# A change to a kernel

A Trainium2 kernel in Tile for eight cores. Each change is traced through the code before it is run; then its result is given, and at the end why.

## The inputs

From the reference program:

~~~python
D_MODEL = 2048
BATCH = 1
SEQ = 256
DEPTH = 2
GRID_W = 64
CTX_LEN = 256
HEAD_DIM = 128
A_Q_HEADS = 8
A_KV_HEADS = 2
B_Q_HEADS = 8
B_KV_HEADS = 2
WINDOW = 128
ATTN_BLOCK = 128
ROPE_THETA = 10000.0
AXIS_DIM = HEAD_DIM // 2
Q_WIDTH = (A_Q_HEADS + B_Q_HEADS) * HEAD_DIM
KV_WIDTH = (A_KV_HEADS + B_KV_HEADS) * HEAD_DIM
ATTN_IN_WIDTH = Q_WIDTH + 2 * KV_WIDTH
HYENA_ORDER = 2
HYENA_IN_WIDTH = (HYENA_ORDER + 1) * D_MODEL
SHORT_CONV = 3
FILTER_EMB = 33
FILTER_HIDDEN = 64
DECAY_TARGET = 1e-2
FAST_DECAY_PCT = 0.3
SLOW_DECAY_PCT = 1.5
MAX_DECAY = math.log(DECAY_TARGET) / FAST_DECAY_PCT
MIN_DECAY = math.log(DECAY_TARGET) / SLOW_DECAY_PCT
D_FF = 4 * D_MODEL
N_MOD = 6
N_ATTN_LAYERS = (DEPTH + 1) // 2
N_HYENA_LAYERS = DEPTH // 2
EPS = 1e-6
kernel_name = 'hybrid_swa_axial_hyena_dit_block'
~~~

The reference program's inputs, by name, type and shape, before any split over the cores:

~~~text
x: bfloat16 [1, 256, 2048]
c: bfloat16 [1, 2048]
ctx: bfloat16 [1, 256, 2048]
c_ctx: bfloat16 [2048]
mod_w: bfloat16 [2, 2048, 12288]
mod_b: bfloat16 [2, 12288]
norm_mix_g: bfloat16 [2, 2048]
norm_mlp_g: bfloat16 [2, 2048]
attn_w_in: bfloat16 [1, 2048, 3072]
attn_w_out: bfloat16 [1, 2048, 2048]
attn_sink: bfloat16 [1, 8]
attn_q_norm: bfloat16 [1, 128]
attn_k_norm: bfloat16 [1, 128]
hy_w_in: bfloat16 [1, 2048, 6144]
hy_b_in: bfloat16 [1, 6144]
hy_conv_w: bfloat16 [1, 3, 6144]
hy_conv_b: bfloat16 [1, 6144]
hy_f_w1: bfloat16 [1, 33, 64]
hy_f_b1: bfloat16 [1, 64]
hy_f_freq1: bfloat16 [1, 64]
hy_f_w2: bfloat16 [1, 64, 64]
hy_f_b2: bfloat16 [1, 64]
hy_f_freq2: bfloat16 [1, 64]
hy_f_w3: bfloat16 [1, 64, 4096]
hy_skip: bfloat16 [1, 2, 2048]
hy_w_out: bfloat16 [1, 2048, 2048]
hy_b_out: bfloat16 [1, 2048]
mlp_w1: bfloat16 [2, 2048, 8192]
mlp_w2: bfloat16 [2, 8192, 2048]
final_g: bfloat16 [2048]
~~~

## The kernel

This version passes the check below. Parts that the changes do not touch are left out, as marked.

~~~python
import contextlib
import math
import ml_dtypes
import numpy as np
import concourse.bass as bass
from concourse import mybir
BF = mybir.dt.bfloat16
F32 = mybir.dt.float32
HF = mybir.dt.float16
ALU = mybir.AluOpType
ACTF = mybir.ActivationFunctionType
AX = mybir.AxisListType
# ... lines 13 to 33 left out
def _tables():
# ... lines 35 to 73 left out
    t["identf"] = np.eye(128, dtype=np.float32)
    return t
def kernel(tc, ins, outs):
    nc = tc.nc
    V, S, G, PE = nc.vector, nc.scalar, nc.gpsimd, nc.tensor
    tb = {k: nc.inline_tensor(v, name="tb_" + k) for k, v in _tables().items()}
    pid = nc.partition_id()
    kvid = pid // 2
    with contextlib.ExitStack() as es:
        cp = es.enter_context(tc.sbuf_pool(name="const", bufs=1))
# ... lines 84 to 90 stand in the diff
        gates = []
        late = []
        ORDER = mybir.DependencyInfo(mybir.DependencyClass.NoSync, mybir.DependencyReason.DATA)
        SYNC = mybir.DependencyInfo(mybir.DependencyClass.Sync, mybir.DependencyReason.DATA)
        def wtile(shape, dt=BF):
            wn[0] += 1
            return wp.tile(list(shape), dt, name=f"w{wn[0]}", tag="w", bufs=NW)
        def wload(dst, src):
            d = nc.sync.dma_start(out=dst, in_=src)
            if len(wdma) >= DEPTH:
                tc.add_manual_dep(d.ins, wdma[-DEPTH].ins.name, SYNC, reason="weight stream depth")
            while gates:
                tc.add_manual_dep(d.ins, gates.pop().ins.name, SYNC, reason="exchange before weights")
            wdma.append(d)
            for _ in range(2):
                if late:
                    o, i = late.pop(0)
                    e = nc.sync.dma_start(out=o, in_=i)
                    tc.add_manual_dep(e.ins, d.ins.name, ORDER, reason="tables between the weights")
            return d
        def wchunk(src3, a, b):
            t = wtile([128, a, b])
            wload(t[:], src3)
            return t
        def psum(tag, shape):
            return ps.tile(list(shape), F32, name=tag, tag=tag, bufs={"acc": 4, "mm": 2, "sm": 2}[tag])
        warm_src = cp.tile([128, 256], BF, name="warm_src")
        nc.vector.memset(warm_src[:], 0.0)
        def warm(n):
            pt = psum("mm", (128, 256))
            for _ in range(n):
                PE.matmul(pt[:], warm_src[:, 0:128], warm_src[:], start=True, stop=True)
        _n = [0]
        def tmp(shape, dt, tag, bufs=2):
            _n[0] += 1
            return wk.tile(list(shape), dt, name=f"{tag}_{_n[0]}", tag=tag, bufs=bufs)
        def mod_w_chunks(l, j):
            src = ins["mod_w"][l, :, bass.ds(pid * 256 + j * 2048, 256)].rearrange("(p k) c -> p k c", k=16)
            return [wchunk(src[:, h * 8 : h * 8 + 8, :], 8, 256) for h in range(2)]
        def half_chunks(ap):
            v = ap.rearrange("(r h p) c -> h p r c", h=2, p=128)
            return [wchunk(v[h], 8, 256) for h in range(2)]
        def w1_chunks(l, hs=(0, 1)):
            v = ins["mlp_w1"][l].rearrange("(r h p) c -> h p r c", h=2, p=128)
            return [[wchunk(v[h, :, 2 * i : 2 * i + 2, :], 2, 1024) for i in range(4)] for h in hs]
        def w2_chunks(l, ks=range(8)):
            v = ins["mlp_w2"][l].rearrange("(k p) c -> k p c", p=128)
            return [wchunk(v[i].unsqueeze(1), 1, 2048) for i in ks]
        ident = cp.tile([128, 128], BF, name="ident")
        crow = cp.tile([128, 2, 16], BF, name="crow")
        S.dma_start(out=crow[:, 0, :], in_=ins["c"][0, :].rearrange("(p k) -> p k", k=16))
        S.dma_start(out=crow[:, 1, :], in_=ins["c_ctx"][:].rearrange("(p k) -> p k", k=16))
        prow = cp.tile([64, 256], BF, name="prow")
        V.memset(prow[:], 0.0)
        def six(ap, n):
            return ap.rearrange("(j c) -> j c", j=n)
        S.dma_start(out=prow[0:6, :], in_=six(ins["mod_b"][0, :], 6)[:, bass.ds(pid * 256, 256)])
        S.dma_start(out=prow[6:12, :], in_=six(ins["mod_b"][1, :], 6)[:, bass.ds(pid * 256, 256)])
        S.dma_start(out=prow[12:14, :], in_=ins["norm_mix_g"][:, :])
        S.dma_start(out=prow[14:16, :], in_=ins["norm_mlp_g"][:, :])
        S.dma_start(out=ident[:], in_=tb["identb"][:, :])
        wm, xin = {}, {}
        def x_load(s, nm):
            for t in range(2):
                xin[s, t] = wtile([128, 2048])
                wload(xin[s, t][:], ins[nm][0, t * 128 : t * 128 + 128, :])
# ... lines 157 to 159 left out
        x_load(1, "ctx")
        per = cp.tile([128, 258], BF, name="per")
        ld(out=per[:], in_=tb["per"][bass.ds(pid, 1), :, :].rearrange("o p c -> (o p) c"))
        rope = cp.tile([128, 2, 2, 128], HF, name="rope")
        ld(out=rope[:], in_=tb["rope"][:, :, :, :])
# ... lines 165 to 180 stand in the diff
        V.memset(onesb[:], 1.0)
        mhalf = cp.tile([128, 4], F32, name="mhalf")
        V.memset(mhalf[:], -0.5)
        def rsqrt(out, ss, scale):
            n = out.shape[-1]
            a = tmp([128, 4], F32, "rsq_a")
            V.tensor_scalar(a[:, 0:n], ss, scale, EPS, op0=ALU.mult, op1=ALU.add)
            return G.tensor_tensor(out, a[:, 0:n], mhalf[:, 0:n], op=ALU.pow)
        prmT = cp.tile([128, 2, 64], F32, name="prmT")
        def param_cols(lo, hi):
            pp = psum("sm", (128, 2, 64))
            for h in range(2):
                PE.matmul(pp[:, h, 0:hi], prow[0:hi, h * 128 : h * 128 + 128], ident[0:hi, 0:hi], start=True, stop=True)
            V.tensor_copy(prmT[:, :, lo:hi], pp[:, :, lo:hi])
        mods = {}
        def do_mod(l, j, n=1, tag="sm"):
            mod_add(l, j, mod_mm(l, j, n, tag), n)
        def mod_mm(l, j, n=1, tag="sm"):
            ch = wm.pop((l, j))
            pm = psum(tag, (128, 2, 2))
            for h in range(2):
                for k in range(16):
                    PE.matmul(
                        pm[:, h, 0:n],
                        ch[k // 8][:, k % 8, h * 128 : h * 128 + 128],
                        cact[:, k, 0:n],
                        start=(k == 0),
                        stop=(k == 15),
                    )
            return pm
        def mod_add(l, j, pm, n=1):
            m = cp.tile([128, 2, 2], F32, name=f"mod{l}{j}")
            bias = prmT[:, :, l * 6 + j : l * 6 + j + 1]
            if n == 2:
                bias = bias.to_broadcast([128, 2, 2])
            V.tensor_tensor(m[:, :, 0:n], pm[:, :, 0:n], bias, op=ALU.add)
            mods[l, j] = m
        def exchange(dst, src, pattern, kind, stream):
            with tc.collective(replica_groups=RG, shared_outs=[dst[:]], sems=1, stream=stream) as cc:
                (rv,) = cc.sems
                inc = cc.remote_dma_broadcast_einops(dst[:], src, remote_sem=rv, **{kind: pattern})
                cc.wait_inc(rv, inc, acquire=[dst[:]])
                return cc.last_trigger
        def gather(dst, src, stream):
            return exchange(dst, src, "R p f -> S p R f", "repeat", stream)
        def recv(i, h):
            return wk.tile([128, 8, 256], BF, name=f"recv{i}{h}", tag=f"recv{i % 2}{h}", bufs=1)
        kT = wk.tile([128, 512], HF, name="kT")
        qT = wk.tile([128, 2, 256], HF, name="qT")
        vv = wk.tile([128, 4, 128], BF, name="vv")
        xss = cp.tile([128, 2, 2, 2], F32, name="xss")
# ... lines 232 to 243 stand in the diff
                op0=ALU.mult,
                op1=ALU.mult,
                accum_out=xss[:, s, 1, t : t + 1],
            )
        def root(s, t):
# ... lines 249 to 264 stand in the diff
                    V.tensor_scalar(hT[s, h][:, r, :], pt[:], a_ap, s_ap, op0=ALU.mult, op1=ALU.add)
                else:
                    S.activation(hT[s, h][:, r, :], pt[:], ACTF.Identity, scale=a_ap, bias=s_ap)
                for f in fill[2 * r : 2 * r + 2]:
                    f()
        def kv_mm(out, s, t, h):
            def one(r):
                PE.matmul(
                    out,
                    hT[s, h][:, r, t * 128 : t * 128 + 128],
                    wkv[h][:, r, :, :].rearrange("p a b -> p (a b)"),
# ... lines 276 to 279 left out
        def run(fs):
            for f in fs:
                f()
        def sqsum(out, in_):
            j = tmp([128, 128], BF, "sqj", 1)
            S.activation(j[:], in_, ACTF.Square, accum_out=out)
        last_root = []
        def rblend(out, ss):
            last_root[:] = [rsqrt(out, ss, 1.0 / 128)]
            V.tensor_scalar(out, out, ff[:, 0:1], ff[:, 1:2], op0=ALU.mult, op1=ALU.add)
        ET = mybir.EngineType
        with tc.manual_schedule(engines={ET.DVE, ET.Pool, ET.PE}):
            cact = cp.tile([128, 16, 2], HF, name="cact")
            ce = cp.tile([128, 2, 16], F32, name="ce")
            S.activation(ce[:], crow[:], ACTF.Exp, scale=-1.0)
            V.tensor_scalar(ce[:], ce[:], 1.0, None, op0=ALU.add)
            V.reciprocal(ce[:], ce[:])
            V.tensor_tensor(cact[:].rearrange("p k s -> p s k"), crow[:], ce[:], op=ALU.mult)
            param_cols(0, 16)
            do_mod(0, 1, 2)
            do_mod(0, 0, 2)
            e0 = cp.tile([128, 2, 2, 2], F32, name="e0")
            t1 = tmp([128, 2, 2], F32, "t1")
            V.tensor_scalar(t1[:], mods[0, 1][:], 1.0, None, op0=ALU.add)
# ... lines 304 to 310 stand in the diff
            root(1, 1)
            norm(1, 0)
            norm(1, 1)
            ff = cp.tile([128, 2], F32, name="ff")
            G.tensor_copy(ff[:], per[:, 256:258])
            geff = cp.tile([128, 3, 2, 2, 32], HF, name="geff")
            gf = geff[:].rearrange("p q a b c -> p q (a b c)")
            G.tensor_scalar(gf[:, 1:3], gqk[:], ff[:, 0:1], ff[:, 1:2], op0=ALU.mult, op1=ALU.add)
            G.tensor_scalar(gf[:, 1, :], gf[:, 1, :], 128.0**-0.5, 0.0, op0=ALU.mult, op1=ALU.add)
            G.tensor_copy(gf[:, 0, :], gf[:, 1, :])
            rt = cp.tile([128, 2, 2, 3, 2, 2, 32], HF, name="rt")
            ropev = rope[:].rearrange("p t s (a b c) -> p t s a b c", a=2, b=2)
            for t in range(2):
                G.tensor_tensor(
                    rt[:, t, 0].rearrange("p q a b c -> p q (a b c)"),
                    gf,
                    rope[:, t, 0, :].unsqueeze(1).to_broadcast([128, 3, 128]),
                    op=ALU.mult,
                )
                for b in range(2):
                    G.tensor_tensor(
                        rt[:, t, 1, :, :, b],
                        geff[:, :, :, 1 - b],
                        ropev[:, t, 1, :, b].unsqueeze(1).to_broadcast([128, 3, 2, 32]),
                        op=ALU.mult,
                    )
            nsink = cp.tile([128, 2], F32, name="nsink")
            nf = cp.tile([128, 1], F32, name="nf")
# ... lines 339 to 350 stand in the diff
            turn_h(0, 0, kv_mm(ckv[0][:], 1, 0, 0) + kv_mm(ckv[1][:], 1, 1, 0))
            turn_h(0, 1, kv_mm(ckv[0][:], 1, 0, 1) + kv_mm(ckv[1][:], 1, 1, 1))
            snk = cp.tile([128, 2], BF, name="snk")
            late.append((snk[:], ins["attn_sink"][0:1, :].to_broadcast([128, 2])))
            xown = wk.tile([128, 2, 256], BF, name="xown", tag="xsq", bufs=2)
            for t in range(2):
                late.append((xown[:, t, :], ins["x"][0, t * 128 : t * 128 + 128, bass.ds(pid * 256, 256)]))
            late.append((prow[16:19, :], six(ins["hy_b_in"][0, :], 3)[:, bass.ds(pid * 256, 256)]))
            for k in range(3):
                late.append(
                    (prow[19 + 3 * k : 22 + 3 * k, :], six(ins["hy_conv_w"][0, k, :], 3)[:, bass.ds(pid * 256, 256)])
                )
# ... lines 363 to 369 stand in the diff
            late.append((delta[:], tb["delta"][bass.ds(pid, 1), :].to_broadcast([128, 256])))
            feats = tmp([33, 256], F32, "f_feats", 1)
            late.append((feats[:], tb["feats"][:, :]))
            fprow = cp.tile([4, 64], BF, name="fprow")
            for k, nm in enumerate(("hy_f_b1", "hy_f_freq1", "hy_f_b2", "hy_f_freq2")):
                late.append((fprow[k : k + 1, :], ins[nm][0:1, :]))
            fw1 = cp.tile([33, 64], BF, name="fw1")
            late.append((fw1[:], ins["hy_f_w1"][0]))
            fw2 = cp.tile([64, 64], BF, name="fw2")
            late.append((fw2[:], ins["hy_f_w2"][0]))
            identf = cp.tile([128, 128], F32, name="identf")
            late.append((identf[:], tb["identf"][:, :]))
            fw3 = tmp([64, 2, 256], BF, "f_w3", 1)
            late.append((fw3[:], ins["hy_f_w3"][0].rearrange("k (o c) -> k o c", o=2)[:, :, bass.ds(pid * 256, 256)]))
            fw = cp.tile([128, 2, 384], HF, name="fw")
            late.append((fw[:], tb["fw"][:, :, :]))
            iv = cp.tile([96, 4, 256], HF, name="iv")
            late.append((iv[:], tb["iv"][:, :, :]))
            for j in (2, 4, 3):
                wm[0, j] = mod_w_chunks(0, j)
            wo = half_chunks(ins["attn_w_out"][0])
# ... lines 391 to 393 left out
            xkv = [psum("acc", (128, 2, 2, 2, 32)) for _ in range(2)]
# ... lines 395 to 398 left out
            for t in range(2):
                pt = ckv[t]
                kss = tmp([128, 1], F32, "kss")
                sqsum(kss[:], pt[:, 0:128])
                S.activation(vv[:, 2 + t, :], pt[:, 128:256], ACTF.Copy)
                kns[t] = tmp([128, 1], F32, "rk")
                rblend(kns[t][:], kss[:])
            for t in range(2):
                kn = tmp([128, 128], HF, "kn")
# ... lines 408 to 410 left out
                p2 = psum("sm", (128, 128))
                PE.matmul(p2[:], kn[:], ident[:], start=True, stop=True)
                S.activation(kT[:, 256 + t * 128 : 384 + t * 128], p2[:], ACTF.Copy)
            def x_post(t):
                pt = xkv[t]
                pf = pt[:].rearrange("p h a b c -> p h (a b c)")
                kss = tmp([128, 1], F32, "kss")
                sqsum(kss[:], pf[:, 0, :])
                S.activation(vv[:, t, :], pf[:, 1, :], ACTF.Copy)
# ... lines 420 to 434 left out
            def q_mm(t):
                pt = pqs[t] = psum("acc", (128, 2, 128))
# ... lines 437 to 449 left out
            G.tensor_scalar(nsink[:], snk[:], nf1[:, 0:1], nf[:, 0:1], op0=ALU.mult, op1=ALU.add)
        def q_rope(t):
            pt = pqs[t]
            qk = tmp([128, 2, 2, 2, 32], HF, "qk")
            qkf = qk[:].rearrange("p h a b c -> p h (a b c)")
            S.activation(qkf, pt[:], ACTF.Copy)
            ssq = tmp([128, 2], F32, "ssq")
            for h in (0, 1):
                sqsum(ssq[:, h : h + 1], pt[:, h, :])
            ra = tmp([128, 2, 128], HF, "ra")
            rb = tmp([128, 2, 2, 2, 32], HF, "rb")
# ... lines 461 to 463 left out
            V.tensor_tensor(ra[:], ra[:], rb[:].rearrange("p h a b c -> p h (a b c)"), op=ALU.add)
            p2 = psum("sm", (128, 2, 128))
            for h in range(2):
                PE.matmul(p2[:, h, :], ra[:, h, :], ident[:], start=True, stop=True)
# ... lines 468 to 470 left out
            V.tensor_scalar(a[:, 0:2], ssq[:], 1.0 / 128, EPS, op0=ALU.mult, op1=ALU.add)
            G.tensor_tensor(rqs[t][:], a[:, 0:2], mhalf[:, 0:2], op=ALU.pow)
            return p2
        def q_put(t, p2):
            V.tensor_copy(qT[:, :, t * 128 : t * 128 + 128], p2[:])
            V.tensor_scalar(rqs[t][:], rqs[t][:], ff[:, 0:1], ff[:, 1:2], op0=ALU.mult, op1=ALU.add)
            V.tensor_scalar(nrq[t][:], rqs[t][:], -1.0, None, op0=ALU.mult)
        orecv, pts, prs, sts, pTs = [], {}, {}, {}, {}
        def score(h, t):
            pt = pts[h, t] = psum("acc", (128, 512))
            PE.matmul(pt[:], qT[:, h, t * 128 : t * 128 + 128], kT[:], start=True, stop=False)
            o = (1 - t) * 128
            PE.matmul(pt[:, o : o + 128], ident[:], per[:, t * 128 : t * 128 + 128], start=False, stop=True)
        def soft(h, t):
            st = sts[h, t] = tmp([128, 8], F32, "st", 4)
            V.tensor_reduce(st[:, 0:1], pts[h, t][:], axis=AX.X, op=ALU.max)
            V.tensor_scalar(
                st[:, 1:2], st[:, 0:1], nrq[t][:, h : h + 1], nsink[:, h : h + 1], op0=ALU.mult, op1=ALU.min
            )
            pr = prs[h, t] = tmp([128, 512], BF, "pr", 4)
            S.activation(
                pr[:], pts[h, t][:], ACTF.Exp, bias=st[:, 1:2], scale=rqs[t][:, h : h + 1], accum_out=st[:, 2:3]
            )
            S.activation(st[:, 4:5], nsink[:, h : h + 1], ACTF.Exp, scale=-1.0, bias=st[:, 1:2])
        dgs = {}
        def den(h, t):
            st = sts[h, t]
# ... lines 498 to 504 stand in the diff
                pTs[h] = tmp([128, 4, 256], BF, "pT")
            p2 = psum("sm", (128, 4, 128))
            for kt in range(4):
                PE.matmul(p2[:, kt, :], pr[:, kt * 128 : kt * 128 + 128], dg[:], start=True, stop=True)
            return p2
        def put(h, t, p2):
            S.activation(pTs[h][:, 0:2, t * 128 : t * 128 + 128], p2[:, 0:2], ACTF.Copy)
            V.tensor_copy(pTs[h][:, 2:4, t * 128 : t * 128 + 128], p2[:, 2:4])
        def weigh(h):
            po = psum("mm", (128, 256))
# ... lines 515 to 521 stand in the diff
            return trig
        with tc.manual_schedule(engines={ET.DVE, ET.PE}):
            p2 = q_rope(0)
            q_put(0, p2)
            score(0, 0)
            score(1, 0)
            p2 = q_rope(1)
            soft(0, 0)
            q_put(1, p2)
            score(0, 1)
# ... lines 532 to 538 stand in the diff
            soft(1, 1)
            den(1, 0)
            p10 = turn(1, 0)
            p3 = mod_mm(0, 3, 1, "mm")
# ... lines 543 to 550 stand in the diff
            put(0, 1, p01)
# ... lines 552 to 557 stand in the diff
        for h in range(2):
            pt = psum("sm", (128, 256))
            for t in range(2):
                PE.matmul(
# ... lines 562 to 568 stand in the diff
        V.tensor_copy(fpT[:], pf[:])
        fw1f = cp.tile([33, 64], F32, name="fw1f")
        cast = G.tensor_copy(fw1f[:], fw1[:])
        tc.add_manual_dep(cast.ins, last_root[0].ins.name, ORDER, reason="after the norms")
        fw2f = cp.tile([64, 64], F32, name="fw2f")
        cast = G.tensor_copy(fw2f[:], fw2[:])
        tc.add_manual_dep(cast.ins, last_root[0].ins.name, ORDER, reason="after the norms")
        MAGIC = 12582912.0
        def sin_layer(out, pt, c):
            u = tmp([64, 256], F32, "f_su", 1)
            V.tensor_scalar(u[:], pt, fpT[:, c : c + 1], fpT[:, c + 1 : c + 2], op0=ALU.add, op1=ALU.mult)
            n = tmp([64, 256], F32, "f_sn", 1)
            V.tensor_scalar(n[:], u[:], 1.0 / (2 * math.pi), MAGIC, op0=ALU.mult, op1=ALU.add)
            V.tensor_scalar(n[:], n[:], -MAGIC, None, op0=ALU.add)
            V.scalar_tensor_tensor(u[:], n[:], -2 * math.pi, u[:], op0=ALU.mult, op1=ALU.add)
            V.tensor_scalar(u[:], u[:], math.pi, -math.pi, op0=ALU.min, op1=ALU.max)
            S.activation(out, u[:], ACTF.Sin)
        decay = tmp([128, 2, 256], F32, "pT")
        for t in range(2):
            S.activation(decay[:, t, :], delta[:], ACTF.Exp, scale=noffs[:, t : t + 1])
        hid1 = tmp([64, 256], F32, "f_hid1", 1)
        hid2 = tmp([64, 256], BF, "f_hid2", 1)
        def filt_sin1():
            p1 = psum("sm", (64, 256))
            PE.matmul(p1[:], fw1f[:], feats[:], start=True, stop=True)
            sin_layer(hid1[:], p1[:], 0)
        def filt_sin2():
            p1 = psum("sm", (64, 256))
            PE.matmul(p1[:], fw2f[:], hid1[:], start=True, stop=True)
            sin_layer(hid2[:], p1[:], 2)
        hf = tmp([128, 2, 2, 256], BF, "P")
        hsq = tmp([128, 2, 2, 256], BF, "P")
        def filt_time():
            for t in range(2):
                p1 = psum("sm", (128, 2, 256))
                PE.matmul(
                    p1[:].rearrange("p o c -> p (o c)"),
# ... lines 606 to 610 left out
                V.tensor_tensor(hf[:, t], p1[:], decay[:, t, :].unsqueeze(1).to_broadcast([128, 2, 256]), op=ALU.mult)
                G.tensor_tensor(hsq[:, t], hf[:, t], hf[:, t], op=ALU.mult)
# ... lines 613 to 615 left out
        def filt_norm():
            pn = psum("sm", (128, 4))
# ... lines 618 to 636 left out
        def filt_dft(o):
            for g2 in range(2):
                p1 = psum("sm", (96, 2, 256))
# ... lines 640 to 655 left out
        def send_shift(l, j):
            snd = cp.tile([128, 2], BF, name=f"shs{l}{j}")
            V.tensor_copy(snd[:], mods[l, j][:, :, 0])
            rv = cp.tile([128, 8, 2], BF, name=f"shr{l}{j}")
            gather(rv, snd[:], f"sh{l}{j}")
            return rv
        class XSend:
# ... lines 663 to 671 left out
            def half(self, h, pt):
                snd = tmp([128, 256], BF, "xsnd")
                V.scalar_tensor_tensor(snd[:], pt, self.gA[:, h, 0:1], self.xA[:, h, :], op0=ALU.mult, op1=ALU.add)
                V.scalar_tensor_tensor(xT[:, h, :], pt, self.g[:, h, 0:1], xT[:, h, :], op0=ALU.mult, op1=ALU.add)
                S.activation(self.sq[:, h, :], xT[:, h, :], ACTF.Square)
                self.rv[h] = recv(self.i, h)
                self.trig = gather(self.rv[h], snd[:], f"e{self.i}{h}")
            def norms(self):
                pss = psum("sm", (128, 2))
                for t in range(2):
                    for h in range(2):
                        PE.matmul(
                            pss[:, t : t + 1],
                            self.sq[:, h, t * 128 : t * 128 + 128],
                            onesb[:],
                            start=(h == 0),
                            stop=(h == 1),
                        )
                sn = tmp([128, 2], F32, "ssn")
                V.tensor_copy(sn[:], pss[:])
                self.sr = tmp([128, 8, 2], F32, "ssr")
                gates.append(gather(self.sr, sn[:], f"s{self.i}"))
# ... lines 694 to 706 left out
        def out_proj(w, rv, xs, mid=None):
            pts = [psum("mm", (128, 256)) for _ in range(2)]
            for hs in range(2):
                for h in range(2):
                    for r in range(8):
                        PE.matmul(
                            pts[h][:],
                            w[hs][:, r, h * 128 : h * 128 + 128],
                            rv[hs][:, r, :],
                            start=(hs == 0 and r == 0),
                            stop=(hs == 1 and r == 7),
                        )
                if hs == 0 and mid:
                    mid()
            for h in range(2):
                xs.half(h, pts[h][:])
            gates.append(xs.trig)
# ... lines 724 to 736 left out
        def bc2(rsb):
            return rsb[:].unsqueeze(1).to_broadcast([128, 2, 256])
        def proj(accs, w_of, n_tiles, rv, hs):
            for n in range(n_tiles):
                for r in range(8):
                    PE.matmul(
                        accs[n // 2][:, n % 2, :],
                        w_of(hs, r, n),
                        rv[hs][:, r, :],
# ... lines 746 to 753 left out
        def mlp_up(w1, xs, b1, hooks):
            accs = [psum("acc", (128, 2, 256)) for _ in range(4)]
            hid = tmp([128, 8, 256], BF, "hid", 1)
            for hs in range(2):
                for q in range(4):
                    for n in (2 * q, 2 * q + 1):
                        for r in range(8):
                            PE.matmul(
                                accs[q][:, n % 2, :],
                                w1[hs][r // 2][:, r % 2, n * 128 : n * 128 + 128],
                                xs.rv[hs][:, r, :],
# ... lines 765 to 767 left out
                    if hs:
                        t = tmp([128, 2, 256], F32, "hu")
                        V.tensor_tensor(t[:], accs[q][:], bc2(xs.rsb), op=ALU.mult)
                        u = tmp([128, 2, 256], BF, "mu")
                        for n in (2 * q, 2 * q + 1):
                            S.activation(u[:, n % 2], t[:, n % 2], ACTF.Relu, bias=b1[:, n : n + 1])
                        eng = V if q == 3 else G
                        hid_ops.append(eng.tensor_tensor(hid[:, 2 * q : 2 * q + 2, :], u[:], u[:], op=ALU.mult))
                    hooks.get((hs, q), lambda: None)()
# ... lines 777 to 789 stand in the diff
                    for k in ks:
                        PE.matmul(
                            pt[:, d % 2, :],
                            w2[k][:, 0, c : c + 128],
                            hid[:, k, :],
                            start=(d % 2 == 0 and k == 0),
                            stop=(d % 2 == 1 and k == 7),
                        )
            for h in range(2):
                snd = tmp([128, 8, 256], BF, "ysnd")
                pts = {}
                if h == 0:
                    for q in range(2):
                        pts[q] = psum("mm", (128, 2, 256))
                        down(pts[q], h, q, range(6))
                for q in range(4):
                    if q in pts:
                        down(pts[q], h, q, (6, 7))
                    else:
                        pts[q] = psum("mm", (128, 2, 256))
                        down(pts[q], h, q, range(8))
                    if q % 2:
                        V.tensor_copy(snd[:, 2 * q : 2 * q + 2, :], pts[q][:])
# ... lines 813 to 834 stand in the diff
        wm[0, 5] = mod_w_chunks(0, 5)
        for j in (1, 0):
            wm[1, j] = mod_w_chunks(1, j)
        hv = ins["hy_w_in"][0]
# ... lines 839 to 845 stand in the diff
            (0, 3): lambda: filt_dft(0),
            (1, 0): lambda: filt_dft(1),
            (1, 1): lambda: do_mod(0, 5),
            (1, 2): lambda: do_mod(1, 1),
            (1, 3): lambda: do_mod(1, 0),
        }
# ... lines 852 to 860 stand in the diff
        accs = [psum("acc", (128, 2, 256)) for _ in range(3)]
        def proj1(n):
            for r in range(8):
                PE.matmul(
                    accs[n // 2][:, n % 2, :], hw_of(0, r, n), xs.rv[0][:, r, :], start=(n % 2 == 0 and r == 0), stop=False
                )
        b6 = cp.tile([128, 6], F32, name="b6")
        pb6 = psum("mm", (128, 8))
# ... lines 869 to 875 left out
                            sh10[:, r, hs : hs + 1],
                            start=(hs == 0 and r == 0),
                            stop=(hs == 1 and r == 7),
                        )
# ... lines 880 to 890 stand in the diff
        bias6((3, 4, 5))
        V.tensor_copy(b6[:], pb6[:, 0:6])
        us = {}
        ones16 = cp.tile([128, 128], HF, name="ones16")
        G.memset(ones16[:], 1.0)
        bd = cp.tile([128, 2, 128], HF, name="bd")
        cw = cp.tile([128, 2, 3, 3, 128], HF, name="cw")
        for j in (2, 0, 1):
            for h in range(2):
                for k in range(3):
                    i = 19 + 3 * k + j
                    d = G.tensor_scalar(cw[:, h, j, k, :], ident[:], prmT[:, h, i : i + 1], 0.0, op0=ALU.mult, op1=ALU.add)
                    tc.add_manual_dep(d.ins, hid_ops[-2].ins.name, ORDER, reason="after the first MLP")
        wsum = cp.tile([128, 2, 3], F32, name="wsum")
        G.tensor_tensor(wsum[:], prmT[:, :, 19:22], prmT[:, :, 22:25], op=ALU.add)
        G.tensor_tensor(wsum[:], wsum[:], prmT[:, :, 25:28], op=ALU.add)
        uts, ubs = {}, {}
        def u_bias(q):
            j = JS[q]
            b = tmp([128, 2], F32, "mb", 3)
            V.tensor_tensor(b[:], b6[:, 2 * q : 2 * q + 2], prmT[:, :, 16 + j], op=ALU.add)
            t = uts[q] = tmp([128, 2, 258], HF, "ut", 3)
            G.tensor_scalar(t[:, :, 0], b[:], -1.0, 0.0, op0=ALU.mult, op1=ALU.add)
            G.tensor_scalar(t[:, :, 257], b[:], -1.0, 0.0, op0=ALU.mult, op1=ALU.add)
            b2 = ubs[q] = tmp([128, 2], F32, "mb2", 3)
            G.tensor_tensor(b2[:], b[:], wsum[:, :, j], op=ALU.mult)
            G.tensor_tensor(b2[:], b2[:], prmT[:, :, 28 + j], op=ALU.add)
        def u_scale(q):
            V.tensor_tensor(uts[q][:, :, 1:257], accs[q][:], bc2(xs.rsb), op=ALU.mult)
        def u_conv(q, h):
            j = JS[q]
            p = psum("sm", (128, 256))
# ... lines 923 to 925 left out
            S.activation(o[:], p[:], ACTF.Identity, bias=ubs[q][:, h : h + 1])
            us[j, h] = o
        def u_turned(q, h):
            j = JS[q]
            p = psum("sm", (128, 2, 128))
# ... lines 931 to 943 left out
        def proj2(q):
            for n in (2 * q, 2 * q + 1):
                for r in range(8):
                    PE.matmul(accs[q][:, n % 2, :], hw_of(1, r, n), xs.rv[1][:, r, :], start=False, stop=(r == 7 and n % 2 == 1))
        class Conv:
            def __init__(self, o, h, gate, z=None, zt=None):
                self.z, self.o, self.h, self.gate, self.zt = z, o, h, gate, zt
            def turn(self):
                p1 = psum("sm", (128, 2, 128))
                for t in range(2):
                    PE.matmul(p1[:, t, :], self.z[:, t * 128 : t * 128 + 128], ident[:], start=True, stop=True)
                self.zt = tmp([128, 2, 128], BF, "zt")
                V.tensor_copy(self.zt[:], p1[:])
            def fwd(self):
                zt, o, h = self.zt, self.o, self.h
                p2 = psum("mm", (96, 4, 128))
# ... lines 960 to 963 left out
                S.activation(X[:], p2[:], ACTF.Copy)
# ... lines 965 to 967 left out
                G.tensor_tensor(P[:, 2], X[:, 2:4], Hn[:, o, :, hs], op=ALU.mult)
                V.tensor_tensor(P[:, 1], X[:, 0:2], Hf[:, o, 2:4, hs], op=ALU.mult)
                V.tensor_tensor(P[:, 3], X[:, 2:4], Hf[:, o, 0:2, hs], op=ALU.mult)
            def inv(self):
                z, o, h = self.z, self.o, self.h
                p1 = psum("sm", (128, 256))
                k = o * 2 + h
                PE.matmul(p1[:], dsk[:, k, :], z[:], start=True, stop=False)
                n = 0
                for a, base in ((0, 0), (1, 2), (3, 2), (2, 0)):
                    for g in range(2):
                        PE.matmul(p1[:], self.P[:, a, g, :], iv[:, base + g, :], start=False, stop=(n == 7))
                        n += 1
                zz = tmp([128, 256], BF, f"cz{o}{h}", 1)
                V.scalar_tensor_tensor(
                    zz[:], p1[:], hn[:, k : k + 1], self.gate(h)[:], op0=ALU.mult, op1=ALU.mult
                )
                return zz
        for q in range(3):
            u_bias(q)
# ... lines 988 to 995 stand in the diff
        c1[0].fwd()
        u_scale(1)
        c1[1].fwd()
# ... lines 999 to 1003 left out
        warm(4)
        c2 = []
        for h in range(2):
            c2.append(Conv(1, h, lambda h: us[1, h], z=c1[h].inv()))
        u_scale(2)
        do_mod(1, 2, 1, "acc")
        c2[0].turn()
        c2[1].turn()
        warm(4)
# ... lines 1013 to 1016 left out
        do_mod(1, 4, 1, "acc")
        zr = []
        for h in range(2):
            z2 = c2[h].inv()
            rv = recv(5, h)
            trig = gather(rv, z2[:], f"e5{h}")
            zr.append(rv)
        gates.append(trig)
        w2 = w2_chunks(1, range(2))
# ... lines 1026 to 1028 left out
        V.tensor_tensor(gb[:], mods[1, 2][:, :, 0:1], prmT[:, :, 33:34], op=ALU.mult)
        for h in range(2):
            V.tensor_scalar(xT[:, h, :], xT[:, h, :], gb[:, h, 0:1], None, op0=ALU.add)
        xs = XSend(6, Acol(1, 15, 4), mods[1, 2])
        warm(16)
        out_proj(hwo, zr, xs)
        b1 = mlp_bias(w1, sh13, 1)
        xs.norms()
# ... lines 1037 to 1068 stand in the diff
        V.tensor_reduce(ss[:], sr[:].rearrange("p r t -> p t r"), axis=AX.X, op=ALU.add)
        rs = tmp([128, 2], F32, "trs")
        rsqrt(rs[:], ss[:], 1.0 / 2048)
        for t in range(2):
            ot = tmp([128, 8, 2, 128], BF, "ysnd")
            for h in range(2):
                src = frv[h][:].rearrange("p r (t c) -> p r t c", t=2)[:, :, t, :]
                if h:
                    S.activation(ot[:, :, h, :], src, ACTF.Copy, scale=rs[:, t : t + 1])
                else:
                    V.tensor_scalar(ot[:, :, h, :], src, rs[:, t : t + 1], None, op0=ALU.mult)
# ... lines 1080 to 1082 left out
~~~

## The check

Each version is built for the chip and then run in the instruction-level simulator with its race detector on. The run must end, and the outputs must be finite and agree with the reference within bounds. A version can fail by a data race, a semaphore race, a deadlock, NaN or inf, wrong values, a read of memory that it has not written, or a refusal by the build. The simulator fills memory that was never written with NaN and refuses most reads of bytes that still belong to an earlier tile. Tile gives a tile its slot at its first write; tiles of one tag take their slots in the order in which the code first writes them, while other ready work may be reordered; a deadlock over slots is found when the kernel is built. The race detector takes semaphore waits and drains, with what follows from them, as order. Queue order serves between TensorE's matmuls and transposes, except in the row-tile case below; on another engine it does not order a compute instruction's write after an earlier compute instruction's read, whatever the distance. It also counts as data races, when nothing orders them, two engines on one PSUM bank and 32-partition quadrant, reads included; two matmuls from different row tiles of one tiling mode into one bank and quadrant; and two Pool instructions in which different Q7 cores both read or both write the same 16 partitions, the cores being counted from each operand's start partition. A wait on an engine's compute instruction covers its earlier compute instructions. Most reads of SBUF or PSUM bytes last written under another tensor's name are refused, padding included.

## Change 1, to the kernel above

~~~diff
--- before.py
+++ after.py
@@ -84,7 +84,7 @@
         wp = es.enter_context(tc.sbuf_pool(name="wts", bufs=1))
         wk = es.enter_context(tc.sbuf_pool(name="work", bufs=1))
         ps = es.enter_context(tc.psum_pool(name="ps", bufs=1))
-        NW = 24
+        NW = 23
         DEPTH = 3
         wn = [0]
         wdma = []
@@ -165,16 +165,6 @@
         gqk = cp.tile([128, 2, 128], BF, name="gqk")
         ld(out=gqk[:, 0, :], in_=ins["attn_q_norm"][0:1, :].to_broadcast([128, 128]))
         ld(out=gqk[:, 1, :], in_=ins["attn_k_norm"][0:1, :].to_broadcast([128, 128]))
-        x_load(0, "x")
-        wkv, wq = [], []
-        wi = ins["attn_w_in"][0]
-        for h in range(2):
-            t = wtile([128, 8, 2, 128])
-            for q in range(2):
-                src = wi[:, bass.ds(kvid * 128 + 2048 + q * 512, 128)]
-                wload(t[:, :, q, :], src.rearrange("(r h p) c -> h p r c", h=2, p=128)[h])
-            wkv.append(t)
-        wq = half_chunks(wi[:, bass.ds(pid * 256, 256)])
         onesf = cp.tile([128, 128], F32, name="onesf")
         V.memset(onesf[:], 1.0)
         onesb = cp.tile([128, 1], BF, name="onesb")
@@ -232,12 +222,11 @@
         xrs = cp.tile([128, 2, 2], F32, name="xrs")
         hT = {}
         xns = {}
+        junk = wtile([128, 2048])
         def square(s, t):
-            xn = xns.setdefault(s, {})
-            xn[t] = wtile([128, 2048], HF)
-            S.activation(xn[t][:, 0:1024], xin[s, t][:, 0:1024], ACTF.Square, accum_out=xss[:, s, 0, t : t + 1])
+            S.activation(junk[:, 0:1024], xin[s, t][:, 0:1024], ACTF.Square, accum_out=xss[:, s, 0, t : t + 1])
             V.scalar_tensor_tensor(
-                xn[t][:, 1024:2048],
+                junk[:, 1024:2048],
                 xin[s, t][:, 1024:2048],
                 1.0,
                 xin[s, t][:, 1024:2048],
@@ -249,16 +238,16 @@
             V.tensor_tensor(xss[:, s, 0, t : t + 1], xss[:, s, 0, t : t + 1], xss[:, s, 1, t : t + 1], op=ALU.add)
             rsqrt(xrs[:, s, t : t + 1], xss[:, s, 0, t : t + 1], 1.0 / 2048)
         def norm(s, t):
-            V.tensor_scalar(xns[s][t][:], xin[s, t][:], xrs[:, s, t : t + 1], None, op0=ALU.mult)
+            d = xns[s, t] = tmp([128, 128], HF, "dx", 4)
+            V.tensor_scalar(d[:], ident[:], xrs[:, s, t : t + 1], None, op0=ALU.mult)
         def turn_h(s, h, fill=()):
-            xn = xns[s]
             hT[s, h] = wtile([128, 8, 256], HF)
             fill = list(fill)
             for r in range(8):
                 c = (r * 2 + h) * 128
                 pt = psum("mm" if r % 2 else "sm", (128, 256))
                 for t in range(2):
-                    PE.matmul(pt[:, t * 128 : t * 128 + 128], xn[t][:, c : c + 128], ident[:], start=True, stop=True)
+                    PE.matmul(pt[:, t * 128 : t * 128 + 128], xin[s, t][:, c : c + 128], xns[s, t][:], start=True, stop=True)
                 a_ap = e0r[:, r, h * 2 + s : h * 2 + s + 1]
                 s_ap = e0r[:, r, 4 + h * 2 + s : 5 + h * 2 + s]
                 if r % 2 == 0:
@@ -304,7 +293,17 @@
             V.tensor_tensor(e0[:, 0], t1[:], prmT[:, :, 12:13].to_broadcast([128, 2, 2]), op=ALU.mult)
             V.tensor_copy(e0[:, 1], mods[0, 0][:])
             e0r = cp.tile([128, 8, 8], F32, name="e0r")
-            gather(e0r, e0[:].rearrange("p a h s -> p (a h s)"), "e0")
+            gates.append(gather(e0r, e0[:].rearrange("p a h s -> p (a h s)"), "e0"))
+            x_load(0, "x")
+            wkv, wq = [], []
+            wi = ins["attn_w_in"][0]
+            for h in range(2):
+                t = wtile([128, 8, 2, 128])
+                for q in range(2):
+                    src = wi[:, bass.ds(kvid * 128 + 2048 + q * 512, 128)]
+                    wload(t[:, :, q, :], src.rearrange("(r h p) c -> h p r c", h=2, p=128)[h])
+                wkv.append(t)
+            wq = half_chunks(wi[:, bass.ds(pid * 256, 256)])
             square(1, 0)
             square(1, 1)
             root(1, 0)
@@ -339,12 +338,12 @@
             nf1 = cp.tile([128, 1], F32, name="nf1")
             G.tensor_scalar(nf[:], ff[:, 0:1], -NEG, 0.0, op0=ALU.mult, op1=ALU.add)
             G.tensor_scalar(nf1[:], ff[:, 1:2], -1.0, 0.0, op0=ALU.mult, op1=ALU.add)
+            turn_h(1, 0)
             square(0, 0)
-            turn_h(1, 0)
+            turn_h(1, 1)
             square(0, 1)
             root(0, 0)
             root(0, 1)
-            turn_h(1, 1)
             norm(0, 0)
             norm(0, 1)
             ckv = [psum("acc", (128, 256)) for _ in range(2)]
@@ -363,7 +362,8 @@
             late.append((prow[28:31, :], six(ins["hy_conv_b"][0, :], 3)[:, bass.ds(pid * 256, 256)]))
             late.append((prow[31:33, :], ins["hy_skip"][0]))
             late.append((prow[33:34, :], ins["hy_b_out"][:, :]))
-            late.append((prow[34:35, :], ins["final_g"][:].unsqueeze(0)))
+            fgb = cp.tile([128, 256], BF, name="fgb")
+            late.append((fgb[:], ins["final_g"][:].unsqueeze(0).to_broadcast([128, 256])))
             noffs = cp.tile([128, 2], F32, name="noffs")
             late.append((noffs[:], tb["noffs"][:, :]))
             delta = tmp([128, 256], F32, "f_delta", 1)
@@ -498,7 +498,7 @@
             V.tensor_tensor(st[:, 5:6], st[:, 2:3], st[:, 4:5], op=ALU.add)
             V.reciprocal(st[:, 6:7], st[:, 5:6])
             dg = dgs[h, t] = tmp([128, 128], BF, "dg", 4)
-            V.tensor_scalar(dg[:], ident[:], st[:, 6:7], None, op0=ALU.mult)
+            G.tensor_scalar(dg[:], ident[:], st[:, 6:7], 0.0, op0=ALU.mult, op1=ALU.add)
         def turn(h, t):
             pr, dg = prs[h, t], dgs[h, t]
             if t == 0:
@@ -515,7 +515,10 @@
             for kt in range(4):
                 PE.matmul(po[:], vv[:, kt, :], pTs[h][:, kt, :], start=(kt == 0), stop=(kt == 3))
             osend = tmp([128, 256], BF, "osend")
-            V.tensor_copy(osend[:], po[:])
+            if h:
+                V.tensor_copy(osend[:], po[:])
+            else:
+                S.activation(osend[:], po[:], ACTF.Copy)
             rv = recv(1, h)
             trig = gather(rv, osend[:], f"e1{h}")
             orecv.append(rv)
@@ -532,7 +535,6 @@
             score(1, 1)
             soft(1, 0)
             p4 = mod_mm(0, 4, 1, "mm")
-            warm(4)
             soft(0, 1)
             den(0, 0)
             p00 = turn(0, 0)
@@ -543,8 +545,6 @@
             put(0, 0, p00)
             den(0, 1)
             p01 = turn(0, 1)
-            mod_add(0, 4, p4)
-            mod_add(0, 3, p3)
             put(1, 0, p10)
             den(1, 1)
             p11 = turn(1, 1)
@@ -552,6 +552,8 @@
             weigh(0)
             put(1, 1, p11)
             gates.append(weigh(1))
+            mod_add(0, 4, p4)
+            mod_add(0, 3, p3)
         w1 += w1_chunks(0, (1,))
         es.enter_context(tc.manual_schedule(engines={ET.PE}))
         xT = cp.tile([128, 2, 256], F32, name="xT")
@@ -562,7 +564,7 @@
                     pt[:, t * 128 : t * 128 + 128], xown[:, t, h * 128 : h * 128 + 128], ident[:], start=True, stop=True
                 )
             V.tensor_copy(xT[:, h, :], pt[:])
-        param_cols(16, 35)
+        param_cols(16, 34)
         fpT = cp.tile([64, 4], F32, name="fpT")
         pf = psum("sm", (64, 4))
         PE.matmul(pf[:], fprow[:], ident[0:4, 0:4], start=True, stop=True)
@@ -777,13 +779,13 @@
                 if hs == 0:
                     xs.scale()
             return hid
+        def reduce(rv):
+            pt = psum("sm", (128, 256))
+            for r in range(8):
+                PE.matmul(pt[:], ident[:], rv[:, r, :], start=(r == 0), stop=(r == 7))
+            return pt
         def mlp_down(w2, hid, i, after_first, after_send=None):
             res = []
-            def reduce(rv):
-                pt = psum("sm", (128, 256))
-                for r in range(8):
-                    PE.matmul(pt[:], ident[:], rv[:, r, :], start=(r == 0), stop=(r == 7))
-                return pt
             def down(pt, h, q, ks):
                 for d in (2 * q, 2 * q + 1):
                     c = (d * 2 + h) * 128
@@ -813,22 +815,18 @@
                     else:
                         S.activation(snd[:, 2 * q : 2 * q + 2, :], pts[q][:], ACTF.Copy)
                     if h == 1 and q == 1:
-                        then = after_first(lambda: reduce(res[0]))
-                    if h == 1 and q == 2 and then:
-                        then()
+                        after_first(res[0])
                 rv = recv(i, h)
                 trig = exchange(rv, snd[:], "R p S f -> S p R f", "rearrange", f"e{i}{h}")
                 res.append(rv)
                 if h == 0 and after_send:
                     gates.append(trig)
                     after_send()
-            return lambda: reduce(res[1])
+            return res
         sh03 = send_shift(0, 3)
         xs = XSend(2, Acol(0, 14, 4), mods[0, 2])
-        warm(12)
-        filt_sin2()
-        warm(5)
-        out_proj(wo, orecv, xs)
+        warm(6)
+        out_proj(wo, orecv, xs, filt_sin2)
         b1 = mlp_bias(w1, sh03, 0)
         xs.norms()
         w2 = w2_chunks(0)
@@ -839,7 +837,6 @@
         hw = {}
         for j in (2, 0, 1):
             hw[j] = half_chunks(hv[:, bass.ds(pid * 256 + j * 2048, 256)])
-        hwo = half_chunks(ins["hy_w_out"][0])
         hooks = {
             (0, 0): filt_time,
             (0, 2): filt_norm,
@@ -852,9 +849,11 @@
         hid = mlp_up(w1, xs, b1, hooks)
         sh10 = send_shift(1, 0)
         xs = XSend(4, Acol(1, 13, 1), mods[0, 5])
+        hwo = []
         def mod12():
+            hwo.extend(half_chunks(ins["hy_w_out"][0]))
             wm[1, 2] = mod_w_chunks(1, 2)
-        red1 = mlp_down(w2, hid, 3, lambda red: xs.half(0, red()[:]), mod12)
+        res = mlp_down(w2, hid, 3, lambda r: xs.half(0, reduce(r)[:]), mod12)
         JS = (2, 0, 1)
         def hw_of(hs, r, n):
             return hw[JS[n // 2]][hs][:, r, (n % 2) * 128 : (n % 2) * 128 + 128]
@@ -880,11 +879,12 @@
         bias6((0, 1, 2))
         proj1(0)
         proj1(1)
-        xs.half(1, red1()[:])
+        xs.half(1, reduce(res[1])[:])
         gates.append(xs.trig)
-        for n in range(2, 6):
+        proj1(2)
+        xs.norms()
+        for n in range(3, 6):
             proj1(n)
-        xs.norms()
         for j in (4, 3):
             wm[1, j] = mod_w_chunks(1, j)
         w1 = w1_chunks(1)
@@ -988,8 +988,8 @@
         for h in range(2):
             V.tensor_scalar(bd[:, h, :], ident[:], ubs[0][:, h : h + 1], None, op0=ALU.mult)
         proj2(0)
+        proj2(1)
         xs.scale()
-        proj2(1)
         u_scale(0)
         c1 = [Conv(0, h, lambda h: us[0, h], zt=u_turned(0, h)) for h in range(2)]
         proj2(2)
@@ -1037,32 +1037,43 @@
         w2 += w2_chunks(1, range(2, 8))
         wm[1, 5] = mod_w_chunks(1, 5)
         hid = mlp_up(w1, xs, b1, {(1, 2): lambda: do_mod(1, 5)})
-        fsq = tmp([128, 2, 256], BF, "xsq")
         frv = []
-        def final_half(h, pt):
-            g = mods[1, 5]
-            V.scalar_tensor_tensor(xT[:, h, :], pt, g[:, h, 0:1], xT[:, h, :], op0=ALU.mult, op1=ALU.add)
+        fss = cp.tile([128, 2, 2], F32, name="fss")
+        dg5 = cp.tile([128, 2, 128], HF, name="dg5")
+        for h in range(2):
+            V.tensor_scalar(dg5[:, h, :], ident[:], mods[1, 5][:, h, 0:1], None, op0=ALU.mult)
+        xnat = tmp([128, 2, 2, 128], F32, "xA", 1)
+        for h in range(2):
+            p1 = psum("sm", (128, 2, 128))
+            for t in range(2):
+                PE.matmul(p1[:, t, :], xT[:, h, t * 128 : t * 128 + 128], identf[:], start=True, stop=True)
+            V.tensor_copy(xnat[:, h], p1[:])
+        def final_half(h, rv):
+            p1 = psum("sm", (128, 2, 128))
+            for t in range(2):
+                for r in range(8):
+                    PE.matmul(
+                        p1[:, t, :], rv[:, r, t * 128 : t * 128 + 128], dg5[:, h, :], start=(r == 0), stop=(r == 7)
+                    )
+            xf = tmp([128, 2, 128], F32, "hu")
+            V.tensor_tensor(xf[:], p1[:], xnat[:, h], op=ALU.add)
             yf = tmp([128, 256], BF, "xsnd")
-            V.tensor_scalar(yf[:], xT[:, h, :], prmT[:, h, 34:35], None, op0=ALU.mult)
-            S.activation(fsq[:, h, :], xT[:, h, :], ACTF.Square)
-            def send():
-                p1 = psum("sm", (128, 2, 128))
-                for t in range(2):
-                    PE.matmul(p1[:, t, :], yf[:, t * 128 : t * 128 + 128], ident[:], start=True, stop=True)
-                fs = tmp([128, 256], BF, "osend")
-                V.tensor_copy(fs[:], p1[:].rearrange("p t c -> p (t c)"))
-                rv = recv(8, h)
-                gather(rv, fs[:], f"e8{h}")
-                frv.append(rv)
-            return send
-        red1 = mlp_down(w2, hid, 7, lambda red: final_half(0, red()[:]))
-        final_half(1, red1()[:])()
-        pss = psum("sm", (128, 2))
-        for t in range(2):
-            for h in range(2):
-                PE.matmul(pss[:, t : t + 1], fsq[:, h, t * 128 : t * 128 + 128], onesb[:], start=(h == 0), stop=(h == 1))
+            V.tensor_tensor(
+                yf[:].rearrange("p (t c) -> p t c", t=2),
+                xf[:],
+                fgb[:, h * 128 : h * 128 + 128].unsqueeze(1).to_broadcast([128, 2, 128]),
+                op=ALU.mult,
+            )
+            for t in range(2):
+                j = tmp([128, 128], BF, "sqj", 1)
+                S.activation(j[:], xf[:, t, :], ACTF.Square, accum_out=fss[:, h, t : t + 1])
+            rv = recv(8, h)
+            gather(rv, yf[:], f"e8{h}")
+            frv.append(rv)
+        res = mlp_down(w2, hid, 7, lambda r: final_half(0, r))
+        final_half(1, res[1])
         sn = tmp([128, 2], F32, "ssn")
-        V.tensor_copy(sn[:], pss[:])
+        V.tensor_tensor(sn[:], fss[:, 0], fss[:, 1], op=ALU.add)
         sr = tmp([128, 8, 2], F32, "ssr")
         gather(sr, sn[:], "s8")
         ss = tmp([128, 2], F32, "tss")
~~~

### Trace

1. Hunks in order:
   - `NW = 24` → 23: slots of tag "w" (4 KiB per partition each).
   - `x_load(0, "x")`, `wkv`, `wq` leave the preamble.
   - `square` writes one `junk` tile; `norm` makes a diagonal `d` of tag "dx" (4 bufs); `turn_h` multiplies raw `xin` by it.
   - The e0 gather goes into `gates`, and the moved loads follow it.
   - The order of `square(0, ·)` and `turn_h(1, ·)` changes.
   - `fgb` [128,256] replaces `prow` row 34.
   - `den` builds `dg` on Pool.
   - `weigh(0)` evacuates `po` on ScalarE.
   - `warm(4)` goes (PSUM tag "mm").
   - `mod_add(0, 4, p4)` and `mod_add(0, 3, p3)` move from before `put(1, 0, p10)` to after `gates.append(weigh(1))`.
   - `param_cols(16, 34)`.
   - `reduce` is hoisted; `mlp_down` calls `after_first(res[0])` and returns `res`.
   - `filt_sin2` becomes `mid` of `out_proj`; `hwo` loads inside `mod12`; `proj1(2)`, `xs.norms()` and `proj2(1)` are reordered.
   - The final half works in token layout: `dg5`, `xnat`, `fss`, `fgb`.

2. Weight slots. Do 23 suffice at the start? The first writes visible are the mod chunks (the loading lines 157 to 159 are left out), ctx 2, x 2, `wkv` 2, `wq` 2, `junk` 1, then hT 4. With two mod pairs (4 tiles) that is 17. Then `for j in (2, 4, 3)` adds 6, reaching 23, and `wo` makes 25. The first four mod chunks are popped and read by `do_mod(0, 1, 2)` and `do_mod(0, 0, 2)`, ahead of everything that `wo` could hold up. The printed count closes. `junk` is first written in `square(1, 0)`, after the DMA writes of x, `wkv` and `wq` in code order.

3. Gate on e0. Does `gates.pop()` in the first `wload` of x close a cycle? The gather needs `e0`, which needs `mods[0, 1]`, `mods[0, 0]` and `prmT`; none of these reads x, `wkv` or `wq`. No cycle.

4. Diagonal norm. `PE.matmul(pt[...], xin[s, t][:, c : c + 128], xns[s, t][:], ...)` gives sum over p of xin[p,c]·d[p,token] = xin[token,c]·xrs[token], the former value. Four (s,t) pairs fill exactly the four "dx" buffers. `ident` is written by an earlier DMA. `junk` halves are written by ScalarE (0:1024) and VectorE (1024:2048), disjoint; nobody reads them. On VectorE, `square(0, 0)` after `turn_h(1, 0)` waits only for the x load.

5. `fgb`. The old line put `final_g` into `prow[34:35, :]`, a row of 256, so the source is 256 long and the broadcast to [128,256] fits. One late entry replaces one, so the count drained by `wload` is unchanged. `param_cols(16, 34)` reads rows 0 to 33; rows 28:31, 31:33 and 33:34 are still loaded.

6. `den` on Pool: `dg`, `ident` and `st` are SBUF operands, so the PSUM prohibition for GpSimd, as the Trainium skill states it, is not touched. All start at partition 0 and span the same cores. `turn` reads `dg` through Tile's dependency.

7. `weigh(0)` on ScalarE: `S.activation(osend[:], po[:], ACTF.Copy)` reads PSUM and writes bf16 SBUF, both legal.

8. The moved `mod_add` calls. `psum` gives `bufs={"acc": 4, "mm": 2, "sm": 2}[tag]`. The "mm" allocations in the second manual block, by PE order:
   - `p4 = mod_mm(0, 4, 1, "mm")`: first slot.
   - `p3 = mod_mm(0, 3, 1, "mm")`: second slot.
   - `weigh(0)`: `po = psum("mm", (128, 256))`: third.
   - `weigh(1)`: another `po`: fourth.
   
   The four `turn` results are `psum("sm", (128, 4, 128))` and take no "mm" slot. Score tiles are "acc". `q_rope` uses "sm".

9. Who frees the two slots? The reader of `p4` and `p3` is `V.tensor_tensor(m[:, :, 0:n], pm[:, :, 0:n], bias, op=ALU.add)` in `mod_add`. A tile's release depends on all its accessors, so `p4` is held until `mod_add(0, 4, p4)` has run and `p3` until `mod_add(0, 3, p3)`. Before the change both stood after `p01 = turn(0, 1)`, ahead of `weigh(0)`, and both slots were free for the two `po`.

10. Can the additions now run early? Their operands are ready, since `prmT` comes from `param_cols(0, 16)`. But the block opens with `with tc.manual_schedule(engines={ET.DVE, ET.PE})`, which keeps these two engines in written order. The VectorE tail is now: copies of `put(1, 0, p10)`, `den(1, 1)`, `put(0, 1, p01)`, `put(1, 1, p11)`, then `V.tensor_copy(osend[:], po[:])` of `weigh(1)`, then `mod_add(0, 4, p4)`, `mod_add(0, 3, p3)`.

11. Follow the chain. PE's first matmul of `weigh(0)` needs an "mm" slot; both are held, so it needs `mod_add(0, 4, p4)` or `mod_add(0, 3, p3)`. VectorE reaches those only after the copy of `weigh(1)`'s `po`. That copy needs `weigh(1)`'s matmuls. Those stand behind `weigh(0)`'s on PE, and need a slot themselves. The chain is a cycle: PE at `weigh(0)` → VectorE `mod_add` → VectorE copy → PE `weigh(1)` → PE `weigh(0)`. Moving `weigh(0)`'s evacuation to ScalarE does not help, because `po` is never written at all. Even if one slot were somehow free for `weigh(0)`, the cycle does not depend on its evacuation engine.

12. Could an earlier tile or removed `warm(4)` alter this? `warm(4)` took an "mm" tile with no reader between `p4` and `p3`; its removal frees nothing beyond the two. The earlier "mm" tiles of `turn_h` have their readers before this block. The count of two held slots stands.

13. Remaining places, briefly. `final_half`: sum over r and p of rv[p,r,token]·dg5[p,c] with a diagonal gives g[c] times the reduced result in token layout; `xnat` is the transpose of `xT` through `identf`, fp32 on both sides. `mods[1, 5]` is made by the hook `(1, 2)` of the preceding `mlp_up`. `fss[:, h, t]` is written for all four entries before `sn`. `yf` is read as (t c), matching the last loop's `"p r (t c) -> p r t c"`. `hwo` is extended by `mod12` during `mlp_down` for h = 0, before `out_proj(hwo, zr, xs)`. The tag "xA" in `XSend` is left out and stays unjudged. `filt_sin2` as `mid` uses one "sm" tile while `pts` hold the two "mm" tiles, so it closes.

14. Weighing. The wait in step 11 does not depend on timing: two "mm" buffers, both pinned by tiles whose readers follow, in VectorE order, an instruction that needs a third buffer. No other fault was confirmed in the printed lines. A deadlock over slots is found when the kernel is built, before any simulation could show values or races. The forecast is a deadlock over the "mm" PSUM slots at `weigh(0)`.

Verdict before the run: it deadlocks (chance of passing: 4 in 100).

### Result

The version deadlocked.

~~~text
concourse.bass_interp.DeadlockException: Deadlock detected!
Tile recv30_1691 (needed by I-1693, InstRemoteDMABroadcastHostgenTriggerAnt from kernel.py::209) is waiting for a slot of tag 'recv10' of pool 'work' (bufs=1); all of that tag's slots are held by recv10_883.
Tile pT_71_940 (needed by I-941, InstActivation from kernel.py::590) is waiting for a slot of tag 'pT' of pool 'work' (bufs=2); all of that tag's slots are held by pT_62_797, pT_66_813.
Tile mm_876 (needed by I-877, InstMatmult from kernel.py::516) is waiting for a slot of tag 'mm' (without tag= or offset=, a tile's tag is its name) of pool 'ps' (bufs=2); all of that tag's slots are held by mm_754, mm_819.
If the tiles on a line above must be live at the same time, raise bufs= for their tag or give some of them another tag.
Core 0, ins I-878, InstMatmult from kernel.py::516 deadlocked waiting for instruction I-877, InstMatmult from kernel.py::516 to start in instruction I-878
Core 0, ins I-879, InstMatmult from kernel.py::516 deadlocked waiting for instruction I-878, InstMatmult from kernel.py::516 to start in instruction I-879
Core 0, ins I-882, InstActivation from kernel.py::521 deadlocked waiting for instruction I-880, InstMatmult from kernel.py::516 to complete in instruction I-882
Core 0, ins I-887, InstRemoteDMABroadcastHostgenTriggerAnt from kernel.py::211 deadlocked waiting for instruction I-882, InstActivation from kernel.py::521 to complete in instruction I-887
Core 0, ins I-888, InstRemoteWaitInc from kernel.py::212 deadlocked waiting for instruction I-887, InstRemoteDMABroadcastHostgenTriggerAnt from kernel.py::211 to complete in instruction I-888
Core 0, ins I-893, InstMatmult from kernel.py::516 deadlocked waiting for inst
~~~

## Trying a fix

Steps 8 to 11 found it: mm_876, the `po` of `weigh(0)` (matmuls at line 516), waits while mm_754 and mm_819, `p4` and `p3`, hold both slots. The recv10 and pT lines follow from it. A repair must run the reads in `mod_add` before `weigh(0)`.

~~~diff
--- before.py
+++ after.py
@@ -550,9 +550,9 @@
             p11 = turn(1, 1)
             put(0, 1, p01)
+            mod_add(0, 4, p4)
+            mod_add(0, 3, p3)
             weigh(0)
             put(1, 1, p11)
             gates.append(weigh(1))
-            mod_add(0, 4, p4)
-            mod_add(0, 3, p3)
         w1 += w1_chunks(0, (1,))
         es.enter_context(tc.manual_schedule(engines={ET.PE}))
~~~

VectorE now reaches both additions after `put(0, 1, p01)`; they need only finished matmuls and `prmT`. Both "mm" slots are then free for the two `po` tiles, and the additions still stand behind `put(1, 0, p10)` and `den(1, 1)`. No tile or byte is added. The risk is a fault hidden later: the left-out "xA" tag, weight slots with `NW` at 23, or the new final half. None is visible, so passing is likelier than not. Chance of passing: 77 in 100.

The patched version passed the check.

The run confirms that the patch cures the deadlock and that no second fault was hidden behind it; the patched version was not run on a chip. It gives up a part of the change: both additions again precede both `weigh` calls, though still behind `put(0, 1, p01)`. "A repair must run the reads in `mod_add` before `weigh(0)`" is too strong: one of the two reads there frees a slot that the two `po` tiles can use in turn.

## Why change 1 failed

A slot of a PSUM tag is released only after the last accessor of its tile, and `tc.manual_schedule(engines={ET.DVE, ET.PE})` keeps VectorE and TensorE in written order. A reader may therefore not be written behind an instruction that waits, directly or through another engine, for a further tile of the tag while all the tag's slots are held by tiles whose own last accessors also stand behind that instruction. Before the change both `mod_add` calls preceded `weigh(0)`, which protected these lines.

On a chip. The build stops while the instructions are being ordered, so no program exists and nothing reaches a chip.

The trace in hindsight. The forecast of the trace was right, by the right cause. Steps 8 to 11 decided it. The VectorE order in step 10 is the code's: of `den` only the line that writes `dg` went to Pool. The last sentence of step 11 overreaches: with one slot free, the two `po` tiles would use it in turn and there would be no cycle. The chain does not rest on that sentence. Step 2 rested on left-out loads. The "xA" doubt of step 13 is settled by the patched version, which keeps those lines and passes.

To carry over. When a reader of a tile is moved later under a manual schedule, count that tag's bufs across the stretch it now spans. Then check whether an instruction before the reader on its engine waits, directly or through another engine, for another tile of the tag that no slot is left for.
